# A change to a kernel

A Trainium2 kernel in Tile for eight cores. Each change is traced through the code before it is run; then its result is given, and at the end why.

## The inputs

From the reference program:

~~~python
D_MODEL = 1024
BATCH = 1
SEQ = 256
DEPTH = 2
HEAD_DIM = 128
N_Q_HEADS = 8
N_KV_HEADS = 2
Q_PER_KV = N_Q_HEADS // N_KV_HEADS
ATTN_WIDTH = N_Q_HEADS * HEAD_DIM
KV_WIDTH = N_KV_HEADS * HEAD_DIM
WINDOW = 128
BLOCK = 128
ROPE_THETA = 10000.0
D_RNN = D_MODEL
N_RNN_BLOCKS = 8
RNN_BLOCK_W = D_RNN // N_RNN_BLOCKS
CONV_W = 4
LRU_C = 8.0
N_IN = ATTN_WIDTH + 2 * KV_WIDTH + 2 * D_RNN + 2 * D_MODEL
SPLITS = [ATTN_WIDTH,
          ATTN_WIDTH + KV_WIDTH,
          ATTN_WIDTH + 2 * KV_WIDTH,
          ATTN_WIDTH + 2 * KV_WIDTH + D_RNN,
          ATTN_WIDTH + 2 * KV_WIDTH + 2 * D_RNN,
          ATTN_WIDTH + 2 * KV_WIDTH + 2 * D_RNN + D_MODEL]
N_GROUPS = 4
EXPERTS_PER_GROUP = 8
N_EXPERTS = N_GROUPS * EXPERTS_PER_GROUP
TOP_K = 2
D_EXPERT = 512
MOE_BLOCK = 128
ALPHA = (2 * DEPTH) ** 0.25
BETA = (8 * DEPTH) ** -0.25
LN_EPS = 1e-5
kernel_name = "hybrid_gqa_rglru_hmoe_encoder"
~~~

The reference program's inputs, by name, type and shape, before any split over the cores:

~~~text
x: bfloat16 [1, 256, 1024]
w_in: bfloat16 [2, 1024, 5632]
w_sink: bfloat16 [2, 8]
w_conv: bfloat16 [2, 4, 1024]
b_conv: bfloat16 [2, 1024]
w_rec_gate: bfloat16 [2, 2, 8, 128, 128]
b_rec_gate: bfloat16 [2, 2, 1024]
w_in_gate: bfloat16 [2, 2, 8, 128, 128]
b_in_gate: bfloat16 [2, 2, 1024]
lru_lambda: bfloat16 [2, 2, 1024]
w_attn_o: bfloat16 [2, 1024, 1024]
w_rnn_o: bfloat16 [2, 1024, 1024]
w_out: bfloat16 [2, 1024, 1024]
ln_g: bfloat16 [2, 2, 1024]
ln_b: bfloat16 [2, 2, 1024]
w_router_group: bfloat16 [2, 1024, 4]
b_router_group: bfloat16 [2, 4]
w_router_expert: bfloat16 [2, 1024, 32]
b_router_expert: bfloat16 [2, 32]
w_exp_gate: bfloat16 [2, 32, 1024, 512]
w_exp_up: bfloat16 [2, 32, 1024, 512]
w_exp_down: bfloat16 [2, 32, 512, 1024]
~~~

## The kernel

This version passes the check below. Parts that the changes do not touch are left out, as marked.

~~~python
import ml_dtypes
import numpy as np
from concourse import mybir
import concourse.bass as bass
EX = ("core_a", "core_b", "hbm")
ALPHA = float(4 ** 0.25)
EPS = 1e-5
CAP = 64
def input_shard_spec():
    return {
        "w_sink": (None, EX),
        "w_conv": (None, None, EX),
        "b_conv": (None, EX),
        "w_rec_gate": (None, None, EX, None, None),
        "b_rec_gate": (None, None, EX),
        "w_in_gate": (None, None, EX, None, None),
        "b_in_gate": (None, None, EX),
        "lru_lambda": (None, None, EX),
        "w_attn_o": (None, None, EX),
        "w_rnn_o": (None, None, EX),
        "w_out": (None, EX, None),
        "w_exp_gate": (None, EX, None, None),
# ... lines 23 to 25 left out
def _tables():
# ... lines 27 to 40 left out
    dm = np.tile(np.eye(32), (4, 4)) / 1024
# ... lines 42 to 44 left out
def kernel(tc, ins, outs):
    nc = tc.nc
    bf, f32, i32 = mybir.dt.bfloat16, mybir.dt.float32, mybir.dt.int32
    AF, OP, AX = mybir.ActivationFunctionType, mybir.AluOpType, mybir.AxisListType
    G = [list(range(8))]
# ... lines 50 to 52 left out
    V, S, P, T = nc.vector, nc.scalar, nc.gpsimd, nc.tensor
    with tc.sbuf_pool(name="const", bufs=1) as cp, tc.sbuf_pool(name="ew", bufs=1) as ew, \
            tc.sbuf_pool(name="work", bufs=1) as wk, tc.sbuf_pool(name="xch", bufs=1) as xp, \
            tc.psum_pool(name="ps", bufs=8) as pp:
        def psum(shape=(128, 512), dt=f32):
            return pp.tile(list(shape), dt, name="ps", tag="ps", bufs=7)
        pid = nc.sync.partition_id()
        ET = mybir.EngineType
# ... lines 61 to 64 left out
        DEP = mybir.DependencyInfo(mybir.DependencyClass.Sync, mybir.DependencyReason.DATA)
        pend = []
        state = {"defer": False, "gate": None, "depth": 2.4}
        def wload(out, in_, cost=0.8):
# ... lines 69 to 72 left out
            if state["gate"] is not None:
                tc.add_manual_dep(d.ins, state["gate"].ins.name, DEP, reason="load window")
                state["gate"] = None
            acc = 0.0
            for c_, p_ in reversed(hist):
                if acc >= state["depth"]:
                    tc.add_manual_dep(d.ins, p_.ins.name, DEP, reason="bounded queue")
# ... lines 80 to 82 left out
        def pump(n, gate=None):
            state["gate"] = gate
            for _ in range(min(n, len(pend))):
                wload(*pend.pop(0))
            state["gate"] = None
        xin = wk.tile([128, 2, 1024], bf, name="xin", tag="w4", bufs=2)
        ht = cp.tile([128, 1152], bf, name="ht")
        rows = cp.tile([22, 128], bf, name="rows")
        lnr = [wk.tile([4, 4, 256], bf, name=f"lnr{i}", tag="w2", bufs=9) for i in range(2)]
        ft = cp.tile([128, 512], f32, name="ft")
        xown = wk.tile([128, 256], bf, name="xown")
        skb = cp.tile([128, 2], bf, name="skb")
# ... lines 95 to 98 left out
        for r0, r1, nm in ((0, 8, "w_conv"), (8, 10, "b_conv"), (10, 14, "b_rec_gate"), (14, 18, "b_in_gate"), (18, 22, "lru_lambda")):
# ... lines 100 to 102 left out
        ident, tri, swp = ht[:, 0:128], ht[:, 128:256], ht[:, 1024:1152]
        maskb = ht[:, 256:768].rearrange("p (b k) -> p b k", b=2)
        cosT, sinT = ft[:, 0:256], ft[:, 256:512]
        wrb = wk.tile([128, 2, 8, 36], bf, name="wrb", tag="w2", bufs=9)
        brb = cp.tile([1, 2, 36], bf, name="brb")
        JOFF = {"xr": 1536, "q": 0, "yr": 2560, "ga": 3584, "gr": 4608}
        wz, wgt, wao, wro, wout = {}, {}, {}, {}, {}
        def load_mix(l):
            wv = ins["w_in"][l].rearrange("(k p) f -> p k f", p=128)
            def lz(n):
                t = wk.tile([128, 8, 128], bf, name=f"wz_{n}", tag=f"wz_{n}")
                if n in ("k", "v"):
                    off = kvg * 128 + (1024 if n == "k" else 1280)
                else:
                    off = pid * 128 + JOFF[n]
                wload(t[:], wv[:, :, bass.ds(off, 128)], 1.46)
                wz[l, n] = t
            def lo(nm, dct):
                t = wk.tile([128, 8, 128], bf, name=nm, tag=nm)
                wload(t[:], ins[nm][l].rearrange("(p k) f -> p k f", p=128))
                dct[l] = t
# ... lines 124 to 130 left out
            g = wk.tile([128, 4, 128], bf, name="wgt", tag="wgt")
# ... lines 132 to 139 left out
            t = wk.tile([128, 1024], bf, name="wout", tag="wout")
            wload(t[:], ins["w_out"][l])
            wout[l] = t
        wg, wu, wd = {}, {}, {}
        def load_exp(l):
            for e in range(4):
                for nm, dct in (("w_exp_gate", wg), ("w_exp_up", wu)):
                    t = ew.tile([128, 8, 512], bf, name="ewt", tag="ewt", bufs=12)
                    src = ins[nm][l, e].rearrange("(k p) f -> p k f", p=128)
                    for q in range(4):
                        wload(t[:, q * 2:q * 2 + 2, :], src[:, q * 2:q * 2 + 2, :])
                    dct[l, e] = t
                t = ew.tile([128, 4, 1024], bf, name="ewt", tag="ewt", bufs=12)
                src = ins["w_exp_down"][l, e].rearrange("(k p) f -> p k f", p=128)
                for q in range(4):
                    wload(t[:, q, :], src[:, q, :])
                wd[l, e] = t
# ... lines 157 to 172 left out
        onesb = cp.tile([128, 128], bf, name="onesb")
        V.memset(onesb[:], 1.0)
        one1 = cp.tile([1, 32], f32, name="one1")
        P.memset(one1[:], 1.0)
        iot = cp.tile([128, 256], f32, name="iot")
        P.iota(iot[:], [[1, 256]], base=-1000, channel_multiplier=0, allow_small_or_imprecise_dtypes=True)
        dum = cp.tile([1, 8], f32, name="dum")
        P.memset(dum[:], 1.0)
        wcd = cp.tile([1, 8], f32, name="wcd")
        P.iota(wcd[0:1, 0:4], [[1, 4]], base=11, channel_multiplier=0, allow_small_or_imprecise_dtypes=True)
        P.memset(wcd[0:1, 4:8], 10.0)
        wps = pp.tile([128, 512], f32, name="wps", tag="wps", bufs=1)
        def warm(n):
            for _ in range(n):
                T.matmul(wps[:, 0:128], onesb[:], onesb[:], start=True, stop=True)
        def preload(fn):
            return S.activation(dum[:, 4:5], dum[:, 0:1], fn)
        xT0 = wk.tile([128, 8, 256], bf, name="xT0", tag="w4", bufs=2)
        eyef = cp.tile([128, 128], f32, name="eyef")
        dmf = cp.tile([128, 128], f32, name="dmf")
        epsb = cp.tile([128, 1], f32, name="epsb")
        par = cp.tile([128, 22], f32, name="par")
        bhalf = cp.tile([128, 8], f32, name="bhalf")
        spw = cp.tile([128, 8, 4], f32, name="spw")
        sp4 = cp.tile([128, 2, 4], f32, name="sp4")
        skf = cp.tile([128, 4], f32, name="skf")
        wrf = cp.tile([128, 2, 8, 36], f32, name="wrf")
        brf = cp.tile([1, 2, 36], f32, name="brf")
        lnt = cp.tile([128, 2, 4, 256], bf, name="lnt")
        dg = cp.tile([128, 2, 4, 128], bf, name="dg")
        lam = par[:, 18:22]
        def setup_x():
            warm(28)
            preload(AF.Exp)
            for b in range(2):
                pt = psum((128, 1024), bf)
                ptv = pt[:].rearrange("p (c t) -> p c t", c=8)
                for c in range(8):
                    T.transpose(ptv[:, c, :], xin[:, b, c * 128:(c + 1) * 128], ident)
                V.tensor_copy(xT0[:, 0:4, b * 128:(b + 1) * 128], ptv[:, 0:4, :])
                S.copy(xT0[:, 4:8, b * 128:(b + 1) * 128], ptv[:, 4:8, :])
            P.tensor_copy(eyef[:], ident)
            P.memset(epsb[:], EPS)
        def setup_par():
            pr = psum((128, 1024), bf)
            T.transpose(pr[:, 0:22], rows[:, :], ident[0:22, 0:22])
            V.tensor_copy(par[:], pr[:, 0:22])
            V.tensor_scalar(spw[:, 1], lam, -1.0, None, op0=OP.mult)
            V.tensor_tensor(spw[:, 1], spw[:, 1], lam, op=OP.min)
            S.activation(spw[:, 2], spw[:, 1], AF.Exp)
            V.tensor_scalar_mul(bhalf[:], par[:, 10:18], 0.5)
            for j in range(4):
                S.mul(dg[:, 0, j], ident, par[:, j:j + 1])
# ... lines 226 to 242 left out
        def setup_pool():
            P.tensor_copy(dmf[:], ht[:, 896:1024])
            for j in range(4):
                P.tensor_scalar(dg[:, 1, j], ident, par[:, 4 + j:5 + j], None, op0=OP.mult)
        def setup_late():
            S.copy(wrf[:].rearrange("p l c f -> p (l c f)"), wrb[:].rearrange("p l c f -> p (l c f)"))
            S.copy(brf[:], brb[:])
        xres = xown
        B = {}
        for n in ("ao", "ro", "mx", "y"):
            B[0, n] = B[1, n] = xp.tile([128, 8, 256], bf, name=f"x_{n}")
        B[0, "x1"] = B[1, "x1"] = xp.tile([128, 8, 256], bf, name="x_x1")
        B[0, "g"] = B[1, "g"] = xp.tile([128, 2, 4], f32, name="x_g")
        B[0, "x2"] = xp.tile([128, 8, 256], bf, name="x_x2")
        xTv = lambda k: xT0[:, k, :]
        B[1, "x2"] = B[1, "x1"]
        with tc.collective(replica_groups=G, shared_outs=[t[:] for t in {id(t): t for t in B.values()}.values()], sems=14) as cc:
            sems = iter(cc.sems)
            def xchg(dst, src, **kw):
                s = next(sems)
                inc = cc.remote_dma_broadcast_einops(dst, src, remote_sem=s, **kw)
                cc.wait_inc(s, inc, acquire=[dst])
            zlast = [None]
            def zmm(l, n):
                ps = psum()
                for k in range(8):
                    zlast[0] = T.matmul(ps[:, 0:256], wz[l, n][:, k, :], xTv(k), start=k == 0, stop=k == 7)
                return ps[:, 0:256]
            def layernorm(l, i, sump, xr_, name):
                pre = wk.tile([128, 256], f32, name="ln_pre", tag="ln_pre")
                sq = wk.tile([128, 256], bf, name="ln_sq", tag="ln_sq")
                st = wk.tile([128, 8], f32, name="ln_st", tag="ln_st")
# ... lines 275 to 286 left out
                y = wk.tile([128, 256], f32, name=name, tag=name)
                yb = wk.tile([128, 256], bf, name=name + "b", tag=name + "b")
# ... lines 289 to 297 left out
                return y, yb
            def colsplit(buf, lhs, rhs, n, scale):
                for s2_ in range(4):
                    pm = psum()
# ... lines 302 to 313 left out
            def sum8(buf):
                ps = psum()
                for r in range(8):
                    T.matmul(ps[:, 0:256], ident, buf[:, r, :], start=r == 0, stop=r == 7)
                return ps[:, 0:256]
            for l in range(2):
# ... lines 320 to 322 left out
                qk = wk.tile([128, 2, 256], bf, name="qk", tag="qk")
                rp = wk.tile([128, 2, 2, 256], bf, name="rp", tag="w2", bufs=9)
                def rope_mul(i, zz):
                    V.tensor_tensor(rp[:, i, 0], zz, cosT, op=OP.mult)
                    V.tensor_tensor(rp[:, i, 1], zz, sinT, op=OP.mult)
                prq = psum()
                def rope_add(i):
                    T.matmul(prq[:, i * 256:(i + 1) * 256], ident, rp[:, i, 0], start=True, stop=False)
                    T.matmul(prq[:, i * 256:(i + 1) * 256], swp, rp[:, i, 1], start=False, stop=True)
# ... lines 332 to 341 left out
                xrs = wk.tile([128, 260], bf, name="xrs", tag="xrs")
                P.memset(xrs[:, 0:2], 0.0)
                P.memset(xrs[:, 258:260], 0.0)
                def scores():
                    for b in range(2):
                        T.matmul(pss[:, b * 256:(b + 1) * 256], ident, maskb[:, b, :], start=True, stop=False)
                        T.matmul(pss[:, b * 256:(b + 1) * 256], qk[:, 0, b * 128:(b + 1) * 128], qk[:, 1, :], start=False, stop=True)
# ... lines 349 to 363 left out
                sm = wk.tile([128, 8, 2], f32, name="sm", tag="sm")
                V.tensor_reduce(sm[:, 0, :], pss[:].rearrange("p (b k) -> p b k", b=2), axis=AX.X, op=OP.max)
                V.tensor_scalar(sm[:, 1, :], sm[:, 0, :], -isq, skf[:, 2 + l:3 + l], op0=OP.mult, op1=OP.min)
                xc = wk.tile([128, 256], bf, name="xc", tag="xc")
                vT = wk.tile([128, 256], bf, name="vT", tag="vT")
                S.activation(xc[:], pcv[:, 0:256], AF.Identity, bias=par[:, 8 + l:9 + l])
                pe_ = wk.tile([128, 2, 256], f32, name="pe", tag="w2", bufs=9)
# ... lines 371 to 374 left out
                tr = wk.tile([128, 4, 256], f32, name="tr", tag="w4", bufs=2)
# ... lines 376 to 381 left out
                vs = wk.tile([128, 2, 128], bf, name="vs", tag="vs")
                V.tensor_copy(vs[:], pv[:, 0:256].rearrange("p (b d) -> p b d", b=2))
                def gate(g):
                    ci = (0 if g < 2 else 4) + l * 2 + g % 2
                    S.activation(tr[:, g], pgs_[g // 2][:, (g % 2) * 256:(g % 2) * 256 + 256], AF.Tanh, bias=bhalf[:, ci:ci + 1], scale=0.5)
                aa = wk.tile([128, 2, 256], f32, name="aa", tag="w2", bufs=9)
                tl = wk.tile([128, 2, 256], f32, name="tl", tag="w2", bufs=9)
                a2 = tr[:, 0:2]
                uu = tr[:, 2:4]
                hh = wk.tile([128, 2, 256], f32, name="hh", tag="w2", bufs=9)
                def decay(d):
                    sc = l * 2 + d
                    S.activation(aa[:, d], tr[:, d], AF.Exp, bias=sp4[:, 1, sc:sc + 1], scale=sp4[:, 1, sc:sc + 1])
                    S.activation(tl[:, d], tr[:, d], AF.Tanh, bias=sp4[:, 0, sc:sc + 1], scale=sp4[:, 0, sc:sc + 1])
# ... lines 396 to 398 left out
                pb = wk.tile([128, 2, 256], bf, name="pb", tag="pb")
# ... lines 400 to 406 left out
                pT = wk.tile([128, 2, 256], bf, name="pT", tag="pT")
# ... lines 408 to 416 left out
                ao = wk.tile([128, 256], bf, name="ao", tag="ao")
# ... lines 418 to 428 left out
                yr = wk.tile([128, 256], f32, name="yr", tag="yr")
                y2 = wk.tile([128, 256], f32, name="y2", tag="y2")
                tg = wk.tile([128, 2, 256], f32, name="tg", tag="w2", bufs=9)
# ... lines 432 to 444 left out
                ro = wk.tile([128, 256], bf, name="ro", tag="ro")
# ... lines 446 to 461 left out
                mgb = wk.tile([128, 256], bf, name="mgb", tag="mgb")
                py = [psum(), psum()]
                def proj(i):
                    w, n = ((wao, "ao"), (wro, "ro"))[i]
                    for k in range(8):
                        T.matmul(py[i][:, 0:256], w[l][:, k, :], B[l, n][:, k, :], start=k == 0, stop=k == 7)
# ... lines 468 to 474 left out
                pmx = wk.tile([128, 8, 256], bf, name="pmx", tag="w4", bufs=2)
# ... lines 476 to 492 left out
                x1T = wk.tile([128, 2, 128], f32, name="x1T", tag="x1T")
# ... lines 494 to 498 left out
                lg = wk.tile([32, 36], f32, name="lg", tag="lg")
                rt = wk.tile([32, 16], f32, name="rt", tag="rt")
                ge = wk.tile([32, 8], f32, name="ge", tag="ge")
                em = wk.tile([32, 32], f32, name="em", tag="em")
                pe2 = wk.tile([32, 32], f32, name="pe2", tag="pe2")
                V.tensor_copy(lg[:], pl[0:32, 0:36])
                V.tensor_reduce(rt[:, 0:1], lg[:, 0:4], axis=AX.X, op=OP.max)
                V.tensor_scalar_mul(rt[:, 1:2], rt[:, 0:1], -1.0)
                S.activation(ge[:, 0:4], lg[:, 0:4], AF.Exp, bias=rt[:, 1:2], accum_out=rt[:, 2:3])
                V.tensor_scalar(ge[:, 4:8], lg[:, 0:4], rt[:, 0:1], -1e30, op0=OP.is_lt, op1=OP.mult)
                V.tensor_tensor(em[:].rearrange("p (g e) -> p g e", g=4), lg[:, 4:36].rearrange("p (g e) -> p g e", g=4),
                                ge[:, 4:8].unsqueeze(2).broadcast_to([32, 4, 8]), op=OP.add)
                V.max(rt[:, 8:16], em[:])
                V.tensor_scalar_mul(rt[:, 3:4], rt[:, 8:9], -1.0)
                S.activation(pe2[:], em[:], AF.Exp, bias=rt[:, 3:4])
                V.scalar_tensor_tensor(em[:], em[:], rt[:, 9:10], pe2[:], op0=OP.is_ge, op1=OP.mult, accum_out=rt[:, 4:5])
                V.tensor_tensor(rt[:, 5:6], rt[:, 4:5], rt[:, 2:3], op=OP.mult)
                V.reciprocal(rt[:, 6:7], rt[:, 5:6])
                gt = wk.tile([32, 32], f32, name="gt", tag="gt")
# ... lines 518 to 521 left out
                warm(64)
                Gm = B[l, "g"]
                mk = wk.tile([128, 2, 4], bf, name="mk", tag="mk")
                V.tensor_scalar(mk[:], Gm[:], 0.0, None, op0=OP.is_gt)
                pk = psum()
                T.matmul(pk[:, 0:4], tri, mk[:, 0, :], start=True, stop=True)
                T.matmul(pk[:, 4:8], onesb[:], mk[:, 0, :], start=True, stop=False)
                T.matmul(pk[:, 4:8], tri, mk[:, 1, :], start=False, stop=True)
                T.matmul(pk[:, 8:12], onesb[:], mk[:, 0, :], start=True, stop=False)
                T.matmul(pk[:, 8:12], onesb[:], mk[:, 1, :], start=False, stop=True)
                rk = wk.tile([128, 2, 4], f32, name="rk", tag="rk")
                V.scalar_tensor_tensor(rk[:].rearrange("p h e -> p (h e)"), mk[:].rearrange("p h e -> p (h e)"), -1000.0, pk[:, 0:8], op0=OP.mult, op1=OP.add)
                cnt = wk.tile([128, 8], i32, name="cnt", tag="cnt")
                sel = wk.tile([128, 2, 4, CAP], bf, name="sel", tag="sel")
                slg = wk.tile([128, 2, 4, CAP], bf, name="slg", tag="slg")
                for h in range(2):
                    V.tensor_tensor(sel[:, h], iot[:, 0:CAP].unsqueeze(1).broadcast_to([128, 4, CAP]),
                                    rk[:, h, :].unsqueeze(2).broadcast_to([128, 4, CAP]), op=OP.is_equal)
                    P.tensor_tensor(slg[:, h], sel[:, h], Gm[:, h, :].unsqueeze(2).broadcast_to([128, 4, CAP]), op=OP.mult)
                cd = wk.tile([1, 16], f32, name="cd", tag="cd")
                xe = wk.tile([128, 8, 4 * CAP], bf, name="xe", tag="w4", bufs=2)
                for pr_ in range(2):
                    for c4 in range(2):
                        px = psum()
                        for c in range(4):
                            k = c4 * 4 + c
                            for h in range(2):
                                T.matmul(px[:, c * 128:(c + 1) * 128], B[l, "x1"][:, k // 2 * 2 + h, k % 2 * 128:(k % 2 + 1) * 128],
                                         sel[:, h, pr_ * 2:pr_ * 2 + 2].rearrange("p e s -> p (e s)"), start=h == 0, stop=h == 1)
                        (S.copy if c4 else V.tensor_copy)(xe[:, c4 * 4:c4 * 4 + 4, pr_ * 128:(pr_ + 1) * 128], px[:].rearrange("p (c s) -> p c s", c=4))
                    if pr_ == 0:
                        V.scalar_tensor_tensor(cd[0:1, 0:4], pk[0:1, 8:12], float(CAP), wcd[0:1, 0:4], op0=OP.is_gt, op1=OP.mult, accum_out=cd[0:1, 8:9])
                        V.scalar_tensor_tensor(cd[0:1, 4:8], pk[0:1, 8:12], 128.0, wcd[0:1, 4:8], op0=OP.is_gt, op1=OP.mult, accum_out=cd[0:1, 9:10])
                        V.tensor_copy(cnt[:, 0:4], pk[:, 8:12])
                        V.tensor_tensor(cd[0:1, 10:11], cd[0:1, 8:9], cd[0:1, 9:10], op=OP.add)
                        V.tensor_scalar(cd[0:1, 10:11], cd[0:1, 10:11], -10.0, 0.0, op0=OP.add, op1=OP.max)
                        V.tensor_scalar(cnt[0:1, 4:5], cd[0:1, 10:11], 5.0, None, op0=OP.min)
                sgT = wk.tile([128, 2, 8, 2, 16], bf, name="sgT", tag="sgT")
                def gates_T():
                    pst = psum((128, 1024), bf)
                    for pr_ in range(2):
                        for h in range(2):
                            T.transpose(pst[:, (pr_ * 2 + h) * 128:(pr_ * 2 + h + 1) * 128],
                                        slg[:, h, pr_ * 2:pr_ * 2 + 2, :].rearrange("p e s -> p (e s)"), ident)
                    for pr_ in range(2):
                        V.tensor_copy(sgT[:, pr_].rearrange("p r h l -> p h r l"),
                                      pst[:, pr_ * 256:(pr_ + 1) * 256].rearrange("p (h r l) -> p h r l", h=2, r=8))
                part = wk.tile([128, 8, 256], bf, name="part", tag="w4", bufs=2)
                def experts(e):
                    hid = wk.tile([128, 4, 128], bf, name="hid", tag="hid", bufs=4)
                    th = wk.tile([128, 4, 128], f32, name="th", tag="w2", bufs=9)
                    pgs = []
                    for w in (wg, wu):
                        pg_ = psum()
                        pgv = pg_[:, 0:4 * CAP].rearrange("p (j s) -> p j s", j=4)
                        for j in range(4):
                            for k in range(8):
                                T.matmul(pgv[:, j, :], w[l, e][:, k, j * 128:(j + 1) * 128], xe[:, k, e * CAP:(e + 1) * CAP], start=k == 0, stop=k == 7)
                        pgs.append(pgv)
                    S.activation(th[:, :, 0:CAP], pgs[0], AF.Tanh, scale=0.5)
                    V.scalar_tensor_tensor(th[:, :, 0:CAP], th[:, :, 0:CAP], 1.0, pgs[0], op0=OP.add, op1=OP.mult)
                    V.tensor_tensor(hid[:, :, 0:CAP], th[:, :, 0:CAP], pgs[1], op=OP.mult)
                    return hid
                def down(pr_, hids):
                    if pr_ == 0:
                        yh = [wk.tile([128, 2, 256], bf, name=n_, tag=n_) for n_ in ("pb", "pT")]
                    else:
                        yt = wk.tile([128, 4, 256], bf, name="yt", tag="w2", bufs=9)
                        yh = [yt[:, 0:2], yt[:, 2:4]]
                    for hf in range(2):
                        pd = psum()
                        for j in range(4):
                            for i in range(2):
                                T.matmul(pd[i * 64:(i + 1) * 64, :], hids[pr_ * 2 + i][:, j, 0:CAP], wd[l, pr_ * 2 + i][:, j, hf * 512:(hf + 1) * 512],
                                         start=j == 0, stop=j == 3)
                        (V.tensor_copy if hf == 0 else S.copy)(yh[hf][:, :, :] if pr_ == 0 else yh[hf], pd[:].rearrange("p (q f) -> p q f", q=2))
                    return yh
                class Extra:
                    def __init__(self, e, base, n):
                        self.e, self.n, self.sp = e, n, n == 64
                        self.ns, self.nf = (2, 256) if self.sp else (1, 512)
                        s2 = wk.tile([128, 2, 128], bf, name="s2", tag="s2")
                        g2 = wk.tile([128, 2, 128], bf, name="g2", tag="g2")
                        for h in range(2):
                            V.tensor_scalar(s2[:, h, 0:n], iot[:, base:base + n], rk[:, h, e:e + 1], None, op0=OP.is_equal)
                        self.x2 = x2 = wk.tile([128, 8, 128], bf, name="x2e", tag="w2", bufs=9)
                        for c4 in range(2):
                            px_ = psum()
                            for c in range(4):
                                k = c4 * 4 + c
                                for h in range(2):
                                    T.matmul(px_[:, c * n:(c + 1) * n], B[l, "x1"][:, k // 2 * 2 + h, k % 2 * 128:(k % 2 + 1) * 128], s2[:, h, 0:n],
                                             start=h == 0, stop=h == 1)
                            (S.copy if c4 else V.tensor_copy)(x2[:, c4 * 4:c4 * 4 + 4, 0:n], px_[:, 0:4 * n].rearrange("p (c s) -> p c s", c=4))
                        for h in range(2):
                            for d in range(128 // n):
                                V.tensor_scalar(g2[:, h, d * n:(d + 1) * n], s2[:, h, 0:n], Gm[:, h, e:e + 1], None, op0=OP.mult)
                        self.gT = gT = wk.tile([128, 8, 2, 16], bf, name="gT", tag="gT")
                        pt_ = psum((128, 1024), bf)
                        for h in range(2):
                            T.transpose(pt_[:, h * 128:(h + 1) * 128], g2[:, h, :], ident)
                        S.copy(gT[:].rearrange("p r h l -> p h r l"), pt_[:, 0:256].rearrange("p (h r l) -> p h r l", h=2, r=8))
                    def gate_up(self):
                        n, ns, nf = self.n, self.ns, self.nf
                        pgu = []
                        for w in (wg, wu):
                            pg_ = psum()
                            for k in range(8):
                                for i in range(ns):
                                    T.matmul(pg_[i * n:(i + 1) * n, 0:nf], self.x2[:, k, 0:n], w[l, self.e][:, k, i * nf:(i + 1) * nf], start=k == 0, stop=k == 7,
                                             tile_position=(0, i * n))
                            pgu.append(pg_[:, 0:nf])
                        th = wk.tile([128, 512], f32, name="th", tag="w2", bufs=9)
                        hid = wk.tile([128, 4, 128], bf, name="hidx", tag="w2", bufs=9)
                        self.hf = hid[:].rearrange("p j s -> p (j s)")
                        S.activation(th[:, 0:nf], pgu[0], AF.Tanh, scale=0.5)
                        V.scalar_tensor_tensor(th[:, 0:nf], th[:, 0:nf], 1.0, pgu[0], op0=OP.add, op1=OP.mult)
                        V.tensor_tensor(self.hf[:, 0:nf], th[:, 0:nf], pgu[1], op=OP.mult)
                    def turn(self):
                        n, ns, nf = self.n, self.ns, self.nf
                        pt2 = psum((128, 1024), bf)
                        nj = nf // 128
                        for j in range(nj):
                            T.transpose(pt2[:, j * 128:(j + 1) * 128], self.hf[:, j * 128:(j + 1) * 128], ident)
                        self.hT = hT = wk.tile([128, 4, 128], bf, name="hTx", tag="w2", bufs=9)
                        V.tensor_copy(hT[:, :, 0:n].rearrange("p (i j) s -> p j i s", i=ns), pt2[:, 0:nf].rearrange("p (j i s) -> p j i s", j=nj, i=ns))
                    def down(self):
                        e, hT = self.e, self.hT
                        self.y = y_ = wk.tile([128, 1024], bf, name="y_", tag="w2", bufs=9)
                        if self.sp:
                            pd_ = psum()
                            for j in range(4):
                                for i in range(2):
                                    T.matmul(pd_[i * 64:(i + 1) * 64, :], hT[:, j, 0:64], wd[l, e][:, j, i * 512:(i + 1) * 512], start=j == 0, stop=j == 3,
                                             tile_position=(0, i * 64))
                            V.tensor_copy(y_[:, 0:256], pd_[:, 0:256])
                            S.copy(y_[:, 256:512], pd_[:, 256:512])
                        else:
                            for hf in range(2):
                                pd_ = psum()
                                for j in range(4):
                                    T.matmul(pd_[:, :], hT[:, j, :], wd[l, e][:, j, hf * 512:(hf + 1) * 512], start=j == 0, stop=j == 3)
                                (S.copy if hf else V.tensor_copy)(y_[:, hf * 512:(hf + 1) * 512], pd_[:, :])
                    def back(self, out, r, q, start, stop=True):
                        r0, c0 = (q // 2 * 64, q % 2 * 256) if self.sp else (0, q * 256)
                        T.matmul(out, self.gT[r0:r0 + self.n, r].rearrange("p h l -> p (h l)"), self.y[r0:r0 + self.n, c0:c0 + 256],
                                 start=start, stop=stop, tile_position=(r0, q * 32))
                hids, ys, pms = [], [], []
                def comb(i, stop):
                    for r in range(8):
                        for q in range(4):
                            T.matmul(pms[r // 2][q * 32:(q + 1) * 32, r % 2 * 256:(r % 2 + 1) * 256], sgT[:, i, r].rearrange("p h l -> p (h l)"),
                                     ys[i][q // 2][:, q % 2], start=i == 0 and r % 2 == 0, stop=stop, tile_position=(0, q * 32))
                def moe(extra):
                    x_ = Extra(extra, 64, 64) if extra is not None else None
                    hids3 = hids + [experts(3)]
                    if x_:
                        x_.gate_up()
                    pms[:] = [psum() for _ in range(4)]
                    ys[1:] = []
                    comb(0, False)
                    ys.append(down(1, hids3))
                    if x_:
                        x_.turn()
                        x_.down()
                    for s2_ in range(4):
                        pm = pms[s2_]
                        for c in range(2):
                            r = s2_ * 2 + c
                            for q in range(4):
                                T.matmul(pm[q * 32:(q + 1) * 32, c * 256:(c + 1) * 256], sgT[:, 1, r].rearrange("p h l -> p (h l)"),
                                         ys[1][q // 2][:, q % 2], start=False, stop=not x_ and c == 1, tile_position=(0, q * 32))
                            if x_:
                                for q in range(4):
                                    x_.back(pm[q * 32:(q + 1) * 32, c * 256:(c + 1) * 256], r, q, False, c == 1)
                        (S.copy if s2_ % 2 else V.tensor_copy)(part[:, s2_ * 2:s2_ * 2 + 2, :], pm[:].rearrange("p (c f) -> p c f", c=2))
                def overflow(e, base, n):
                    x_ = Extra(e, base, n)
                    x_.gate_up()
                    x_.turn()
                    x_.down()
                    for s2_ in range(4):
                        pc_ = psum()
                        for c in range(2):
                            for q in range(4):
                                x_.back(pc_[q * 32:(q + 1) * 32, c * 256:(c + 1) * 256], s2_ * 2 + c, q, True)
                        dst = part[:, s2_ * 2:s2_ * 2 + 2, :]
                        V.tensor_tensor(dst, dst, pc_[:].rearrange("p (c f) -> p c f", c=2), op=OP.add)
                eng3 = (ET.PE, ET.Activation, ET.DVE)
                code = nc.values_load(cnt[0:1, 4:5], engines=eng3, min_val=0, max_val=5)
                tc.switch_hint({g: code for g in eng3}, 6, label=f"moe{l}")
                for e in range(3):
                    hids.append(experts(e))
                    if e == 0:
                        gates_T()
                ys.append(down(0, hids))
                for arm in tc.Switch({g: code for g in eng3}, 6, hint=f"moe{l}"):
                    moe(arm - 1 if 1 <= arm <= 4 else None)
                    if arm == 5:
                        for e in range(4):
                            ce = nc.values_load(cnt[0:1, e:e + 1], engines=eng3, min_val=0, max_val=256)
                            with tc.If({g: ce for g in eng3} if False else ce > CAP):
                                overflow(e, 64, 64)
                                with tc.If(ce > 128):
                                    overflow(e, 128, 128)
                if l == 0:
                    state["defer"] = True
                    load_exp(1)
                    state["defer"] = False
                xchg(B[l, "y"][:], part[:], rearrange="R p S f -> S p R f")
                w_y = preload(AF.Sqrt)
                warm(8)
                if l == 0:
                    pump(9, w_y)
                x2, x2b = layernorm(l, 1, sum8(B[l, "y"]), x1, "xn")
                xres = x2
                if l == 0:
                    px2 = psum((128, 1024), bf)
                    for c in range(2):
                        T.transpose(px2[:, c * 128:(c + 1) * 128], x2b[:, c * 128:(c + 1) * 128], ident)
                    x2T = wk.tile([128, 256], bf, name="x2T", tag="x2T")
                    w_x2 = V.tensor_copy(x2T[:], px2[:, 0:256])
                    pump(12, w_x2)
                    xchg(B[0, "x2"][:], x2T[:], repeat="R p f -> S p R f")
                    preload(AF.Exp)
                    warm(45)
                    x2v = B[0, "x2"][:].rearrange("p r (c q t) -> p r c q t", c=2, q=4)
                    xTv = lambda k: x2v[:, :, k % 2, k // 2, :]
                else:
                    xchg(B[1, "x2"][:], x2b[:], repeat="R (k l) d -> S (R l) k d", sizes={"k": 8})
                    ov = outs[0][0].rearrange("(r h l) (q d) -> h r l q d", h=2, l=16, q=4)
                    sv = B[1, "x2"][:].rearrange("p (q h) d -> p q h d", h=2)
                    for h in range(2):
                        (nc.sync if h else nc.scalar).dma_start(out=ov[h], in_=sv[:, :, h, :])
            ms.__exit__(None, None, None)
~~~

## The check

Each version is built for the chip and then run in the instruction-level simulator with its race detector on. The run must end, and the outputs must be finite and agree with the reference within bounds. A version can fail by a data race, a semaphore race, a deadlock, NaN or inf, wrong values, a read of memory that it has not written, or a refusal by the build. The simulator fills memory that was never written with NaN and refuses most reads of bytes that still belong to an earlier tile. Tile gives a tile its slot at its first write; tiles of one tag take their slots in the order in which the code first writes them, while other ready work may be reordered; a deadlock over slots is found when the kernel is built.

## Change 1, to the kernel above

~~~diff
--- before.py
+++ after.py
@@ -556,6 +556,8 @@
                         V.tensor_tensor(cd[0:1, 10:11], cd[0:1, 8:9], cd[0:1, 9:10], op=OP.add)
                         V.tensor_scalar(cd[0:1, 10:11], cd[0:1, 10:11], -10.0, 0.0, op0=OP.add, op1=OP.max)
                         V.tensor_scalar(cnt[0:1, 4:5], cd[0:1, 10:11], 5.0, None, op0=OP.min)
+                ov = wk.tile([128, 4], f32, name="ov", tag="ov")
+                V.tensor_scalar(ov[:], pk[:, 8:12], float(CAP), None, op0=OP.is_gt)
                 sgT = wk.tile([128, 2, 8, 2, 16], bf, name="sgT", tag="sgT")
                 def gates_T():
                     pst = psum((128, 1024), bf)
@@ -582,89 +584,81 @@
                     V.scalar_tensor_tensor(th[:, :, 0:CAP], th[:, :, 0:CAP], 1.0, pgs[0], op0=OP.add, op1=OP.mult)
                     V.tensor_tensor(hid[:, :, 0:CAP], th[:, :, 0:CAP], pgs[1], op=OP.mult)
                     return hid
-                def down(pr_, hids):
+                def down_mm(pr_):
+                    pds = [psum(), psum()]
+                    for j in range(4):
+                        for hf in range(2):
+                            for i in range(2):
+                                T.matmul(pds[hf][i * 64:(i + 1) * 64, :], hids[pr_ * 2 + i][:, j, 0:CAP], wd[l, pr_ * 2 + i][:, j, hf * 512:(hf + 1) * 512],
+                                         start=j == 0, stop=j == 3)
+                    return pds
+                def down_ev(pr_, pds):
                     if pr_ == 0:
                         yh = [wk.tile([128, 2, 256], bf, name=n_, tag=n_) for n_ in ("pb", "pT")]
                     else:
                         yt = wk.tile([128, 4, 256], bf, name="yt", tag="w2", bufs=9)
                         yh = [yt[:, 0:2], yt[:, 2:4]]
                     for hf in range(2):
-                        pd = psum()
+                        (V.tensor_copy if hf == 0 else S.copy)(yh[hf][:, :, :] if pr_ == 0 else yh[hf], pds[hf][:].rearrange("p (q f) -> p q f", q=2))
+                    return yh
+                def xprep(rks, gts, base, bk):
+                    s2 = wk.tile([128, 2, 64], bf, name="s2", tag="s2")
+                    g2 = wk.tile([128, 2, 128], bf, name="g2", tag="g2")
+                    for h in range(2):
+                        V.tensor_scalar(s2[:, h, :], iot[:, base:base + 64], rks[h], None, op0=OP.is_equal)
+                    x2 = wk.tile([128, 8, 64], bf, name="x2e", tag="w2", bufs=9)
+                    for c4 in range(2):
+                        px_ = bk[:, c4 * 256:(c4 + 1) * 256]
+                        for c in range(4):
+                            k = c4 * 4 + c
+                            for h in range(2):
+                                T.matmul(px_[:, c * 64:(c + 1) * 64], B[l, "x1"][:, k // 2 * 2 + h, k % 2 * 128:(k % 2 + 1) * 128], s2[:, h, :],
+                                         start=h == 0, stop=h == 1)
+                        (S.copy if c4 else V.tensor_copy)(x2[:, c4 * 4:c4 * 4 + 4, :], px_.rearrange("p (c s) -> p c s", c=4))
+                    for h in range(2):
+                        for d in range(2):
+                            V.tensor_scalar(g2[:, h, d * 64:(d + 1) * 64], s2[:, h, :], gts[h], None, op0=OP.mult)
+                    gT = wk.tile([128, 8, 2, 16], bf, name="gT", tag="gT")
+                    pt_ = bk.bitcast(bf)
+                    for h in range(2):
+                        T.transpose(pt_[:, h * 128:(h + 1) * 128], g2[:, h, :], ident)
+                    S.copy(gT[:].rearrange("p r h l -> p h r l"), pt_[:, 0:256].rearrange("p (h r l) -> p h r l", h=2, r=8))
+                    return x2, gT
+                class Extra:
+                    def __init__(self, e, prep, b0, b1):
+                        self.e, self.b0, self.b1 = e, b0, b1
+                        self.x2, self.gT = prep
+                    def gate_up(self):
+                        pgu = []
+                        for wi, w in enumerate((wg, wu)):
+                            pg_ = self.b0[:, wi * 256:(wi + 1) * 256]
+                            for k in range(8):
+                                for i in range(2):
+                                    T.matmul(pg_[i * 64:(i + 1) * 64, :], self.x2[:, k, :], w[l, self.e][:, k, i * 256:(i + 1) * 256], start=k == 0, stop=k == 7,
+                                             tile_position=(0, i * 64))
+                            pgu.append(pg_)
+                        th = wk.tile([128, 512], f32, name="th", tag="w2", bufs=9)
+                        self.hf = wk.tile([128, 256], bf, name="hidx", tag="w2", bufs=9)
+                        S.activation(th[:, 0:256], pgu[0], AF.Tanh, scale=0.5)
+                        V.scalar_tensor_tensor(th[:, 0:256], th[:, 0:256], 1.0, pgu[0], op0=OP.add, op1=OP.mult)
+                        V.tensor_tensor(self.hf[:], th[:, 0:256], pgu[1], op=OP.mult)
+                    def turn(self):
+                        pt2 = self.b0.bitcast(bf)
+                        for j in range(2):
+                            T.transpose(pt2[:, j * 128:(j + 1) * 128], self.hf[:, j * 128:(j + 1) * 128], ident)
+                        self.hT = wk.tile([128, 4, 64], bf, name="hTx", tag="w2", bufs=9)
+                        V.tensor_copy(self.hT[:].rearrange("p (i j) s -> p j i s", i=2), pt2[:, 0:256].rearrange("p (j i s) -> p j i s", j=2, i=2))
+                    def down(self):
+                        self.y = wk.tile([128, 512], bf, name="y_", tag="w2", bufs=9)
                         for j in range(4):
                             for i in range(2):
-                                T.matmul(pd[i * 64:(i + 1) * 64, :], hids[pr_ * 2 + i][:, j, 0:CAP], wd[l, pr_ * 2 + i][:, j, hf * 512:(hf + 1) * 512],
-                                         start=j == 0, stop=j == 3)
-                        (V.tensor_copy if hf == 0 else S.copy)(yh[hf][:, :, :] if pr_ == 0 else yh[hf], pd[:].rearrange("p (q f) -> p q f", q=2))
-                    return yh
-                class Extra:
-                    def __init__(self, e, base, n):
-                        self.e, self.n, self.sp = e, n, n == 64
-                        self.ns, self.nf = (2, 256) if self.sp else (1, 512)
-                        s2 = wk.tile([128, 2, 128], bf, name="s2", tag="s2")
-                        g2 = wk.tile([128, 2, 128], bf, name="g2", tag="g2")
-                        for h in range(2):
-                            V.tensor_scalar(s2[:, h, 0:n], iot[:, base:base + n], rk[:, h, e:e + 1], None, op0=OP.is_equal)
-                        self.x2 = x2 = wk.tile([128, 8, 128], bf, name="x2e", tag="w2", bufs=9)
-                        for c4 in range(2):
-                            px_ = psum()
-                            for c in range(4):
-                                k = c4 * 4 + c
-                                for h in range(2):
-                                    T.matmul(px_[:, c * n:(c + 1) * n], B[l, "x1"][:, k // 2 * 2 + h, k % 2 * 128:(k % 2 + 1) * 128], s2[:, h, 0:n],
-                                             start=h == 0, stop=h == 1)
-                            (S.copy if c4 else V.tensor_copy)(x2[:, c4 * 4:c4 * 4 + 4, 0:n], px_[:, 0:4 * n].rearrange("p (c s) -> p c s", c=4))
-                        for h in range(2):
-                            for d in range(128 // n):
-                                V.tensor_scalar(g2[:, h, d * n:(d + 1) * n], s2[:, h, 0:n], Gm[:, h, e:e + 1], None, op0=OP.mult)
-                        self.gT = gT = wk.tile([128, 8, 2, 16], bf, name="gT", tag="gT")
-                        pt_ = psum((128, 1024), bf)
-                        for h in range(2):
-                            T.transpose(pt_[:, h * 128:(h + 1) * 128], g2[:, h, :], ident)
-                        S.copy(gT[:].rearrange("p r h l -> p h r l"), pt_[:, 0:256].rearrange("p (h r l) -> p h r l", h=2, r=8))
-                    def gate_up(self):
-                        n, ns, nf = self.n, self.ns, self.nf
-                        pgu = []
-                        for w in (wg, wu):
-                            pg_ = psum()
-                            for k in range(8):
-                                for i in range(ns):
-                                    T.matmul(pg_[i * n:(i + 1) * n, 0:nf], self.x2[:, k, 0:n], w[l, self.e][:, k, i * nf:(i + 1) * nf], start=k == 0, stop=k == 7,
-                                             tile_position=(0, i * n))
-                            pgu.append(pg_[:, 0:nf])
-                        th = wk.tile([128, 512], f32, name="th", tag="w2", bufs=9)
-                        hid = wk.tile([128, 4, 128], bf, name="hidx", tag="w2", bufs=9)
-                        self.hf = hid[:].rearrange("p j s -> p (j s)")
-                        S.activation(th[:, 0:nf], pgu[0], AF.Tanh, scale=0.5)
-                        V.scalar_tensor_tensor(th[:, 0:nf], th[:, 0:nf], 1.0, pgu[0], op0=OP.add, op1=OP.mult)
-                        V.tensor_tensor(self.hf[:, 0:nf], th[:, 0:nf], pgu[1], op=OP.mult)
-                    def turn(self):
-                        n, ns, nf = self.n, self.ns, self.nf
-                        pt2 = psum((128, 1024), bf)
-                        nj = nf // 128
-                        for j in range(nj):
-                            T.transpose(pt2[:, j * 128:(j + 1) * 128], self.hf[:, j * 128:(j + 1) * 128], ident)
-                        self.hT = hT = wk.tile([128, 4, 128], bf, name="hTx", tag="w2", bufs=9)
-                        V.tensor_copy(hT[:, :, 0:n].rearrange("p (i j) s -> p j i s", i=ns), pt2[:, 0:nf].rearrange("p (j i s) -> p j i s", j=nj, i=ns))
-                    def down(self):
-                        e, hT = self.e, self.hT
-                        self.y = y_ = wk.tile([128, 1024], bf, name="y_", tag="w2", bufs=9)
-                        if self.sp:
-                            pd_ = psum()
-                            for j in range(4):
-                                for i in range(2):
-                                    T.matmul(pd_[i * 64:(i + 1) * 64, :], hT[:, j, 0:64], wd[l, e][:, j, i * 512:(i + 1) * 512], start=j == 0, stop=j == 3,
-                                             tile_position=(0, i * 64))
-                            V.tensor_copy(y_[:, 0:256], pd_[:, 0:256])
-                            S.copy(y_[:, 256:512], pd_[:, 256:512])
-                        else:
-                            for hf in range(2):
-                                pd_ = psum()
-                                for j in range(4):
-                                    T.matmul(pd_[:, :], hT[:, j, :], wd[l, e][:, j, hf * 512:(hf + 1) * 512], start=j == 0, stop=j == 3)
-                                (S.copy if hf else V.tensor_copy)(y_[:, hf * 512:(hf + 1) * 512], pd_[:, :])
+                                T.matmul(self.b1[i * 64:(i + 1) * 64, :], self.hT[:, j, :], wd[l, self.e][:, j, i * 512:(i + 1) * 512], start=j == 0, stop=j == 3,
+                                         tile_position=(0, i * 64))
+                        V.tensor_copy(self.y[:, 0:256], self.b1[:, 0:256])
+                        S.copy(self.y[:, 256:512], self.b1[:, 256:512])
                     def back(self, out, r, q, start, stop=True):
-                        r0, c0 = (q // 2 * 64, q % 2 * 256) if self.sp else (0, q * 256)
-                        T.matmul(out, self.gT[r0:r0 + self.n, r].rearrange("p h l -> p (h l)"), self.y[r0:r0 + self.n, c0:c0 + 256],
+                        r0, c0 = q // 2 * 64, q % 2 * 256
+                        T.matmul(out, self.gT[r0:r0 + 64, r].rearrange("p h l -> p (h l)"), self.y[r0:r0 + 64, c0:c0 + 256],
                                  start=start, stop=stop, tile_position=(r0, q * 32))
                 hids, ys, pms = [], [], []
                 def comb(i, stop):
@@ -673,57 +667,70 @@
                             T.matmul(pms[r // 2][q * 32:(q + 1) * 32, r % 2 * 256:(r % 2 + 1) * 256], sgT[:, i, r].rearrange("p h l -> p (h l)"),
                                      ys[i][q // 2][:, q % 2], start=i == 0 and r % 2 == 0, stop=stop, tile_position=(0, q * 32))
                 def moe(extra):
-                    x_ = Extra(extra, 64, 64) if extra is not None else None
-                    hids3 = hids + [experts(3)]
+                    x_ = Extra(extra, xp_, xb[:], pds1[0][:]) if extra is not None else None
                     if x_:
                         x_.gate_up()
-                    pms[:] = [psum() for _ in range(4)]
-                    ys[1:] = []
-                    comb(0, False)
-                    ys.append(down(1, hids3))
+                    ys[1:] = [down_ev(1, pds1)]
                     if x_:
+                        for i_ in range(2):
+                            comb2(i_, False)
                         x_.turn()
                         x_.down()
                     for s2_ in range(4):
                         pm = pms[s2_]
-                        for c in range(2):
-                            r = s2_ * 2 + c
-                            for q in range(4):
-                                T.matmul(pm[q * 32:(q + 1) * 32, c * 256:(c + 1) * 256], sgT[:, 1, r].rearrange("p h l -> p (h l)"),
-                                         ys[1][q // 2][:, q % 2], start=False, stop=not x_ and c == 1, tile_position=(0, q * 32))
-                            if x_:
+                        if not x_ or s2_ >= 2:
+                            comb2(s2_, not x_)
+                        if x_:
+                            for c in range(2):
                                 for q in range(4):
-                                    x_.back(pm[q * 32:(q + 1) * 32, c * 256:(c + 1) * 256], r, q, False, c == 1)
+                                    x_.back(pm[q * 32:(q + 1) * 32, c * 256:(c + 1) * 256], s2_ * 2 + c, q, False, c == 1)
                         (S.copy if s2_ % 2 else V.tensor_copy)(part[:, s2_ * 2:s2_ * 2 + 2, :], pm[:].rearrange("p (c f) -> p c f", c=2))
-                def overflow(e, base, n):
-                    x_ = Extra(e, base, n)
+                def comb2(s2_, last):
+                    for c in range(2):
+                        r = s2_ * 2 + c
+                        for q in range(4):
+                            T.matmul(pms[s2_][q * 32:(q + 1) * 32, c * 256:(c + 1) * 256], sgT[:, 1, r].rearrange("p h l -> p (h l)"),
+                                     ys[1][q // 2][:, q % 2], start=False, stop=last and c == 1, tile_position=(0, q * 32))
+                def overflow(e, base):
+                    x_ = Extra(e, xprep([rk[:, h, e:e + 1] for h in range(2)], [Gm[:, h, e:e + 1] for h in range(2)], base, xb[:]), xb[:], pds1[0][:])
                     x_.gate_up()
                     x_.turn()
                     x_.down()
                     for s2_ in range(4):
-                        pc_ = psum()
                         for c in range(2):
                             for q in range(4):
-                                x_.back(pc_[q * 32:(q + 1) * 32, c * 256:(c + 1) * 256], s2_ * 2 + c, q, True)
+                                x_.back(pms[s2_][q * 32:(q + 1) * 32, c * 256:(c + 1) * 256], s2_ * 2 + c, q, True)
                         dst = part[:, s2_ * 2:s2_ * 2 + 2, :]
-                        V.tensor_tensor(dst, dst, pc_[:].rearrange("p (c f) -> p c f", c=2), op=OP.add)
+                        V.tensor_tensor(dst, dst, pms[s2_][:].rearrange("p (c f) -> p c f", c=2), op=OP.add)
                 eng3 = (ET.PE, ET.Activation, ET.DVE)
-                code = nc.values_load(cnt[0:1, 4:5], engines=eng3, min_val=0, max_val=5)
-                tc.switch_hint({g: code for g in eng3}, 6, label=f"moe{l}")
                 for e in range(3):
                     hids.append(experts(e))
                     if e == 0:
                         gates_T()
-                ys.append(down(0, hids))
-                for arm in tc.Switch({g: code for g in eng3}, 6, hint=f"moe{l}"):
+                        rx = wk.tile([128, 2, 8], f32, name="rx", tag="rx")
+                        for h in range(2):
+                            V.scalar_tensor_tensor(rx[:, h, 0:4], rk[:, h, :], 1.0, ov[:], op0=OP.mult, op1=OP.mult, accum_out=rx[:, h, 4:5])
+                            V.scalar_tensor_tensor(rx[:, h, 0:4], Gm[:, h, :], 1.0, ov[:], op0=OP.mult, op1=OP.mult, accum_out=rx[:, h, 5:6])
+                    if e == 1:
+                        code = nc.values_load(cnt[0:1, 4:5], engines=eng3, min_val=0, max_val=5)
+                pds0 = down_mm(0)
+                ys.append(down_ev(0, pds0))
+                xb = psum()
+                xp_ = xprep([rx[:, h, 4:5] for h in range(2)], [rx[:, h, 5:6] for h in range(2)], 64, xb[:])
+                pms[:] = [psum() for _ in range(4)]
+                comb(0, False)
+                hids.append(experts(3))
+                pds1 = down_mm(1)
+                for arm in tc.Switch({g: code for g in eng3}, 6):
                     moe(arm - 1 if 1 <= arm <= 4 else None)
                     if arm == 5:
                         for e in range(4):
                             ce = nc.values_load(cnt[0:1, e:e + 1], engines=eng3, min_val=0, max_val=256)
                             with tc.If({g: ce for g in eng3} if False else ce > CAP):
-                                overflow(e, 64, 64)
+                                overflow(e, 64)
                                 with tc.If(ce > 128):
-                                    overflow(e, 128, 128)
+                                    overflow(e, 128)
+                                    overflow(e, 192)
                 if l == 0:
                     state["defer"] = True
                     load_exp(1)
~~~

### Trace

1. Hunks in order.
 - `ov` [128,4] f32, new tag, reads `pk[:, 8:12]`.
 - `down` splits into `down_mm` (two banks) and `down_ev` (`pb`/`pT` or `yt` in `w2`).
 - `xprep` takes over selection, x2e (`w2`), `s2`, `g2`, `gT` and works in a given bank `bk`.
 - `Extra` takes that result and two banks; 64 slots only.
 - `moe` uses `xp_`, `xb`, `pds1`, `pms` from outside; `comb2` is new; `overflow` reuses `xb`, `pds1[0]`, `pms`.
 - Top level: `rx`, an earlier `values_load`, `xb`, `xp_`, `pms`, `comb(0)`, `experts(3)` and `down_mm(1)` move before the Switch; `switch_hint` goes. For more than 128 tokens, two 64-slot calls replace one of 128.

2. `ov`, `rx`. `pk[:, 8:12]` comes from all-ones stationary operands, so each of 128 partitions holds the counts. `ov` is 1.0 where a count exceeds 64. The `rx` instruction takes `rk[:, h, :]` [128,4] and `ov` [128,4], both SBUF f32, legal on VectorE. Its accumulator column is a sum, as `cd[0:1, 8:9]` is used. With expert 2 alone over, `rx[:, h, 4:5]` = `rk[:, h, 2]` and `rx[:, h, 5:6]` = `Gm[:, h, 2]`. Columns 6 and 7 are never written and never read. With nothing over, `rx` is 0, `iot[:, 64:128]` runs from -936 to -873, and `s2` is all zeros: finite and unused. Two experts over give a sum that only arm 5 could meet, and arm 5 builds its own `rks` from `rk`. Values hold.

3. Codes and ranges. Count over 64 for expert 0: 11-10 = 1; expert 3: 14-10 = 4; over 128 adds 10 and clips to 5; two experts give at least 23-10, clipped to 5. So arms 1 to 4 have exactly one hot column in `ov`. In arm 5 the bases are 64, 128, 192; the last reads `iot[:, 192:256]`, inside 256 columns.

4. PSUM banks. Tag `ps` has 7 slots. Does the new top level exceed it? `pds0` 2, `xb` 1, `pms` 4 is 7. `experts(3)` needs 2 and waits for `down_ev(0)`, which reads `pds0` and depends on nothing later. Then `pds1` needs 2 and waits for the two `pgs` banks of `experts(3)`, freed by its own `V.scalar_tensor_tensor` and `V.tensor_tensor`. Inside the arms no `psum()` call remains. Peak 7, no cycle.

5. Sharing `xb`. The eight column groups of `xprep` each run h=0 with start then h=1 directly, so no open group loses its bits. `V.tensor_copy` of columns 0 to 255 and the next matmuls into 256 to 511 are in one bank on two engines; Tile orders same-bank pairs in a tensor. The transposes write bytes 0 to 511 through `bk.bitcast(bf)`, a bf16 output for a bf16 input, after the copies that read there. `gate_up` interleaves i=0 and i=1 at partitions 0 and 64, different quadrants; the Trainium skill's PSUM page puts a start's clearing per bank and quadrant, so the two are independent. wi=1 starts only after wi=0 has finished accumulating. `turn` overwrites the bytes of `pgu[0]`, but needs `hf`, which is made after both reads.

6. `turn` and `down`. `hf` has partition i*64+s and column j*128+f, so hidden chunk is 2i+j. `hT` split `(i j)` matches, last trip i=1, j=1 giving chunk 3. `b1` is `pds1[0]`, whose evacuation in `down_ev(1, pds1)` is traced earlier in the same arm, so the overwrite waits. `y` has 512 columns; `back` uses c0 0 or 256 and r0 0 or 64. Addressing is right.

7. `pms` accumulation. `comb(0, False)` starts r=0, 2, 4, 6 per quadrant; odd r finds cleared bits and overwrites. In an arm `comb2` adds with start False, then `back` adds. In arm 1, `comb2` runs for banks 0 and 1 early, and `s2_ >= 2` covers 2 and 3: each bank once. In `overflow` each 256-column piece has one matmul with start, after `part` was copied out. Correct.

8. SBUF tags inside the arms. `w2` has 9 slots: outer x2e 1, then `yt`, th, hidx, hTx, y_, and one x2e per overflow, with earlier ones freed. This fits. `hid` has 4 slots for 4 tiles per layer. `s2` and `g2` of the outer `xprep` are last read in that same `xprep`, so they are free before the Switch.

9. Tag `gT`. The line is `gT = wk.tile([128, 8, 2, 16], bf, name="gT", tag="gT")`, pool `wk` with `bufs=1`: one slot. The outer `xprep` writes tile A there before the Switch. Its readers are `self.gT[r0:r0 + 64, r]` in `back`, in arms 1, 2, 3 and 4, since each `Extra(extra, xp_, ...)` holds it. Does anything else want that slot while A lives? Arm 5 does: `overflow(e, 64)` calls `xprep` again, first-writing tile B under tag `gT` inside the Switch.

10. Can A be released before B? A release depends on all accessors, and A's readers lie in four arms of this Switch. Conditional blocks are scheduled as discrete units, so a tile written outside and read in arms is naturally released in the outer block once the Switch is over. B then needs the slot inside the Switch: B waits for A's release, that waits for the Switch to end, and the Switch cannot end before B is placed. Formerly every `gT` was both written and last read inside one arm, so the slot was free at each arm's end. Only if the builder counts A as released at the end of arm 4 does B get the slot; the printed lines do not settle that.

11. Does the same shape occur elsewhere? x2e has the identical lifetime, but 9 slots absorb it. `xb`, `pds1` and `pms` are passed as existing tiles, so no second allocation is made. `gT` alone has one slot.

12. Remaining names. `comb2` is defined before `moe` is called; `xb`, `xp_`, `pds1` are assigned before the Switch. `ov` is rebound to an output view only after its last read. `values_load` follows the writes of `cnt[0:1, 4:5]`.

13. Weighing. Arithmetic, banks and accumulation groups trace correctly. The remaining fault is the slot cycle on `gT`, met at build whatever arm the data would choose. Forecast: the build reports a deadlock on the one-slot tag `gT`; the alternative is a pass, if a release inside an arm is allowed.

Verdict before the run: it deadlocks (chance of passing: 35 in 100).

### Result

The version deadlocked.

~~~text
concourse.bass_interp.DeadlockException: Deadlock detected!
Tile x2e_1964 (needed by I-1959, BassTileConditionalBlock from kernel.py::729) is waiting for a slot of tag 'w2' of pool 'work' (bufs=9); only 1 of that tag's slots is held (by x2e_1224), but this control-flow block can't start until as many are free as its body uses.
If the tiles on a line above must be live at the same time, raise bufs= for their tag or give some of them another tag.
Core 0, ins I-2319, InstTensorLoad from kernel.py::728 deadlocked waiting for instruction I-1959, BassTileConditionalBlock from kernel.py::729 to start in instruction I-2319
Core 0, ins I-2320, InstTensorLoad from kernel.py::728 deadlocked waiting for instruction I-1959, BassTileConditionalBlock from kernel.py::729 to start in instruction I-2320
Core 0, ins I-2324, InstRegisterAlu from kernel.py::728 deadlocked waiting for instruction I-2320, InstTensorLoad from kernel.py::728 to start in instruction I-2324
Core 0, ins I-2326, InstRegisterAlu from kernel.py::728 deadlocked waiting for instruction I-2320, InstTensorLoad from kernel.py::728 to start in instruction I-2326
Core 0, ins I-2329, InstSeqAssert from kernels/tile_own_781
~~~

## Trying a fix

The `If` on `ce > CAP` in arm 5 (I-1959, line 729) cannot start. Its body makes five `w2` tiles per `overflow` and three `overflow` calls, 15 in all, so it likely asks for all 9 slots. One is held by x2e_1224, made by the `xprep` that the change put before the Switch. Arms 1 to 4 read it through `Extra(extra, xp_, ...)`, so it stays held while arm 5 runs. The `TensorLoad` entries from line 728 wait behind that `If`; the last entry is cut. Step 11 dismissed this tile; step 10 gave the same shape for `gT`, whose single slot arm 5 also wants. A repair can keep both outer tiles out of tags that the arms allocate. Tags `qk` (1024 bytes) and `vs` (512) fit exactly, are idle after attention, and add no SBUF.

~~~diff
--- before.py
+++ after.py
@@ -602,10 +602,10 @@
                         (V.tensor_copy if hf == 0 else S.copy)(yh[hf][:, :, :] if pr_ == 0 else yh[hf], pds[hf][:].rearrange("p (q f) -> p q f", q=2))
                     return yh
-                def xprep(rks, gts, base, bk):
+                def xprep(rks, gts, base, bk, xtag="w2", xbufs=9, gtag="gT"):
                     s2 = wk.tile([128, 2, 64], bf, name="s2", tag="s2")
                     g2 = wk.tile([128, 2, 128], bf, name="g2", tag="g2")
                     for h in range(2):
                         V.tensor_scalar(s2[:, h, :], iot[:, base:base + 64], rks[h], None, op0=OP.is_equal)
-                    x2 = wk.tile([128, 8, 64], bf, name="x2e", tag="w2", bufs=9)
+                    x2 = wk.tile([128, 8, 64], bf, name="x2e", tag=xtag, bufs=xbufs)
                     for c4 in range(2):
                         px_ = bk[:, c4 * 256:(c4 + 1) * 256]
@@ -619,5 +619,5 @@
                         for d in range(2):
                             V.tensor_scalar(g2[:, h, d * 64:(d + 1) * 64], s2[:, h, :], gts[h], None, op0=OP.mult)
-                    gT = wk.tile([128, 8, 2, 16], bf, name="gT", tag="gT")
+                    gT = wk.tile([128, 8, 2, 16], bf, name="gT", tag=gtag)
                     pt_ = bk.bitcast(bf)
                     for h in range(2):
@@ -717,5 +717,5 @@
                 ys.append(down_ev(0, pds0))
                 xb = psum()
-                xp_ = xprep([rx[:, h, 4:5] for h in range(2)], [rx[:, h, 5:6] for h in range(2)], 64, xb[:])
+                xp_ = xprep([rx[:, h, 4:5] for h in range(2)], [rx[:, h, 5:6] for h in range(2)], 64, xb[:], "qk", 1, "vs")
                 pms[:] = [psum() for _ in range(4)]
                 comb(0, False)
~~~

With the outer tiles in `qk` and `vs`, no slot of `w2` or `gT` is held across the Switch, and no arm allocates the two borrowed tags. The next layer writes them after the Switch. Neither tag grows, so the space total stays. Two risks remain: the nested `If` now makes ten `w2` tiles and needs the first `overflow` released, and a left-out line may use the borrowed tags late. A hidden value or race fault is less likely. Chance of passing: 80 in 100.

The patched version passed the check.

The pass, with no chip run, confirms that the 15-tile body starts once no outer tile sits in `w2`, so the patch cures the wait and keeps every early move. Moving x2e and `gT` was tested together, so the `gT` collision is not proven. That `vs` is "idle after attention" rested on left-out lines, as its readers are not printed. The next layer's first writes of `qk` and `vs` now wait for the arms. The code shows no other place to mend.

## Why change 1 failed

The deciding rule comes from the message: a control-flow block that uses none of the tiles already holding a tag's slots starts only when as many slots of that tag are free as its body uses. A tile first written before the Switch and read in some arms keeps its slot during every arm, also in one that never reads it. Tiles that the body would free as it goes do not lower the demand to the peak of live tiles. The demand does not exceed the tag's slots either: the patched body writes 15 tiles on 9 slots and starts when all 9 are free, while with 8 free it could not.

The earlier kernel's If also wrote ten `w2` tiles, but its `Extra` made x2e inside the arm, so none lived across the Switch.

On a chip. The build stops while the instructions are being ordered, so no program exists and nothing reaches a chip.

The trace in hindsight. The forecast of a deadlock was right, but it named the wrong tag: step 10 found the mechanism, an outer tile held until the Switch ends, but applied it to `gT`. Step 8's "This fits" is false: it counted tiles live together "with earlier ones freed", whereas the If needs its slots free before it starts. Step 11's "9 slots absorb it" is false for the same reason, and its "`gT` alone has one slot" drew the search away from `w2`. Step 13's "remaining fault is the slot cycle on `gT`" misses `w2`. Step 10 left the release point open; the result settles that x2e was held. The `gT` collision is likely real too, and the patched version lacks it, holding the outer gT in `vs`. Step 1's "an earlier `values_load`" is false, without effect on the outcome: the change moves that load later, from ahead of the loop over `experts(e)` to `if e == 1` inside it.

To carry over. When a tile's first write moves ahead of a Switch while its readers stay in the arms, take its slot as held throughout, and compare the remaining slots with those that the body of each If inside uses, nested blocks included, not with the peak of tiles alive. A body that writes more tiles of a tag than the tag has slots, and uses none written before it, should be taken to need all of them free, but no more.
